# A change to a kernel

A Trainium2 kernel in raw Bass. Each change is traced through the code before it is run; then its result is given, and at the end why.

## The inputs

From the reference program:

~~~python
D_MODEL = 1024
BATCH = 1
SEQ = 256
DEPTH = 1
CHUNK = 64
Q_BLOCK = 128
POOL_WINDOWS = (2, 4, 8, 16)
N_POOL_GROUPS = len(POOL_WINDOWS)
POOL_GROUP_DIM = D_MODEL // 8
POOL_DIM = N_POOL_GROUPS * POOL_GROUP_DIM
N_HEADS = 8
HEAD_DIM = D_MODEL // 16
V_HEAD_DIM = 2 * HEAD_DIM
QK_DIM = N_HEADS * 2 * HEAD_DIM
V_DIM = N_HEADS * V_HEAD_DIM
IN_DIM = POOL_DIM + 2 * QK_DIM + V_DIM
D_FF = 4 * D_MODEL
N_BRANCHES = 2
EPS = 1e-6
GRID_W = 64
CTX_LEN = 256
MLA_HEADS = 8
MLA_NOPE = 64
MLA_ROPE = 32
MLA_QK = MLA_NOPE + MLA_ROPE
MLA_V = 64
Q_LORA = 384
KV_LORA = 256
NA_HEADS = 8
NA_DIM = 64
NA_WIN_H = 8
NA_WIN_W = 16
MIX_WIDTH = MLA_HEADS * MLA_V + NA_HEADS * NA_DIM
Q_COLS = Q_LORA + NA_HEADS * NA_DIM
KV_COLS = KV_LORA + MLA_ROPE + 2 * NA_HEADS * NA_DIM
N_GROUPS = 4
EXPERTS_PER_GROUP = 4
N_EXPERTS = N_GROUPS * EXPERTS_PER_GROUP
TOP_K_IN_GROUP = 2
D_EXPERT = 512
ROPE_THETA = 10000.0
NORM_EPS = 1e-6
MASK_VALUE = -1e30
_drawn_inputs = setup_inputs
def setup_inputs(seed=0):
    out = dict(first_inputs(seed))
    for name, value in second_inputs(seed + 1).items():
        if name != "x":
            out[name + "_2"] = value
    return out
def setup_inputs(seed=0):
    import zlib
    import numpy as np
    out = dict(_drawn_inputs(seed))
    spreads = {}
    factors = {'b_gate': 8.0,
     'ctx_2': 3.628,
     'b_mod_2': 5.407,
     'norm_attn_g_2': 8.0,
     'norm_ffn_g_2': 8.0,
     'q_a_norm_g_2': 8.0,
     'kv_a_norm_g_2': 8.0,
     'w_uq_2': 4.327,
     'na_rel_bias_2': 8.0,
     'b_router_group_2': 8.0,
     'b_router_expert_2': 31.8,
     'final_norm_g_2': 9.056}
    for name, (base, spread) in spreads.items():
        noise = np.random.default_rng([zlib.crc32(name.encode()), seed]).standard_normal(out[name].shape)
        drawn = base * np.exp(spread * noise) if base else spread * noise
        out[name] = __import__('jax').numpy.asarray(drawn.astype(out[name].dtype))
    for name, factor in factors.items():
        out[name] = (out[name] * factor).astype(out[name].dtype)
    return out
~~~

## The kernel

This version passes the check below. Parts that the changes do not touch are left out, as marked.

~~~python
from contextlib import ExitStack
import numpy as np
import concourse.bass as bass
from concourse import mybir
F32 = mybir.dt.float32
F32R = mybir.dt.float32r
ALU = mybir.AluOpType
ACT = mybir.ActivationFunctionType
AX = mybir.AxisListType
P = 128
S = 256
ST = S // P
D = 1024
KD = D // P
NB = 512
EPS = 1e-6
HEADS = 8
# ... lines 18 to 26 left out
GRID_W, WIN_W = 64, 16
# ... lines 28 to 31 left out
BIG = -1e30
PIECE = 1024
N_PIECES = 5
N_RAW = 4
X_AT, B_AT, C_AT, D_AT, E_AT, G_AT, T_AT, M_AT, Z_AT = 0, 2048, 4096, 6144, 8192, 10240, 14336, 16384, 17408
ARENA = 18432
K_IDENT, K_DIST, K_SLOPE = 0, 128, 640
K_TRI, K_IOTA, K_ROPE, K_COLMASK, K_ONES = 128, 640, 768, 832, 896
K_COLS, K_SEL = 1664, 1792
K_MHALF = 1922
K_MODROWS = 1024
K_LAM = 1986
COLS = [("g_mix", 8), ("g_ffn", 8), ("norm_attn_g", 8), ("pool_scale", 4), ("g_q", 1), ("g_k", 1),
        ("g_sub", 1), ("q_a_g", 3), ("kv_a_g", 2), ("c", 8), ("c_ctx", 8)]
COL0, _at = {}, 0
for _n, _w in COLS:
    COL0[_n] = _at
    _at += _w
N_COLS = _at
def mod_units(*chunks):
    return [("w_mod", n, 8, 512, 1) for n in chunks]
def block_one_units():
    t = []
    t += [("w_in", n, 8, 512, 1) for n in range(7)]
    t += [("w_gate", n, 8, 512, 1) for n in range(4)]
# ... lines 57 to 96 left out
class Halves:
    def __init__(self, view, at, nk, toks):
        self.view, self.at, self.nk, self.toks = view, at, nk, toks
        self.h, self.l = view(at, nk, toks), view(at + nk * toks, nk, toks)
# ... lines 101 to 106 left out
    def lo_span(self, k, n):
        return self.view(self.at + (self.nk + k) * self.toks, n * self.toks)
SHARING = {
    "turned": (("hT", 4), ("q", 4), ("k", 4), ("yaT", 4), ("mT", 4), ("h2", 4), ("hid", 16), ("hxT", 4), ("nk", 4),
# ... lines 111 to 117 left out
    "scored": (("na", 16), ("ml", 16)), "peaks": (("na", 16), ("ml", 16)), "probs": (("na", 16), ("ml", 16)),
# ... lines 119 to 121 left out
    "moved": (("u", 2), ("v", 4), ("nk", 4), ("nv", 4), ("nkT", 4), ("nq", 2), ("nqT", 4), ("qm", 4), ("q2T", 4)),
# ... lines 123 to 134 left out
class Shared:
    def __init__(self, nc, ctx, dram):
# ... lines 137 to 139 left out
        self.whi = sb("weights_hi", N_PIECES * PIECE, F32R)
        self.wlo = sb("weights_lo", N_PIECES * PIECE, F32R)
        self.R = sb("split_arena", 12800, F32R)
        self.arena_x, self.arena = sb("arena_x", B_AT), sb("arena", ARENA - D_AT)
        self.K = sb("constants", 2048)
        self.stats = sb("stats", 1024)
        with nc.sbuf_tensor("arena_middle", [P, D_AT - B_AT], F32) as m:
            self.middle = m
        self.middle_split = ctx.enter_context(nc.sbuf_tensor("arena_middle_split", [P, D_AT - B_AT], F32R))
        self.ps = ctx.enter_context(nc.psum_tensor("psum", [P, 8, NB], F32))
        self.B = [self.ps[:, i, :] for i in range(8)]
# ... lines 151 to 158 left out
    def at(self, name, n):
        return self.sem(name), n + (TURNS[name][1] if name in TURNS else 0)
    def f(self, at, *dims):
        n = int(np.prod(dims))
        first, arena = (0, self.arena_x) if at < B_AT else (B_AT, self.middle) if at < D_AT else (D_AT, self.arena)
        return split_dims(arena[:, at - first:at - first + n], dims)
    def ms(self, at, *dims):
        n = int(np.prod(dims))
        return split_dims(self.middle_split[:, at - B_AT:at - B_AT + n], dims)
# ... lines 168 to 170 left out
    def k(self, at, *dims):
        n = int(np.prod(dims))
        return split_dims(self.K[:, at:at + n], dims)
    def stat(self, n):
        a = self.stats[:, self.stat_at:self.stat_at + n]
        self.stat_at += n
        assert self.stat_at <= 1024
        return a
    def col(self, name, k):
        return self.k(K_COLS + COL0[name] + k, 1)
    def plan_weights(self):
        self.loads, self.pieces, self.first, self.last = [], [], {}, {}
        for name, n, kt, w, chunks in UNITS:
            blocks = [(k, c, (k * chunks + c) * w, w) for k in range(kt) for c in range(chunks)]
            per = PIECE // w if chunks == 1 else chunks
            cut = [blocks[i:i + per] for i in range(0, len(blocks), per)]
            self.first[name, n] = len(self.pieces)
            for i in range(0, len(cut), 2):
                pair = cut[i:i + 2]
                c0 = pair[0][0][2]
                self.loads.append(Load(name, n, c0, pair[-1][-1][2] + w))
                for bl in pair:
                    self.pieces.append(Piece(len(self.loads) - 1, bl[0][2] - c0, len(bl) * w,
# ... lines 194 to 199 stand in the diff
        return self.raw[:, r0:r0 + pc.cols]
    def hi_piece(self, j):
        at = (j % N_PIECES) * PIECE
        return self.whi[:, at:at + self.pieces[j].cols]
    def lo_piece(self, j):
        at = (j % N_PIECES) * PIECE
        return self.wlo[:, at:at + self.pieces[j].cols]
    def mod_place(self, n):
        s = n if n < 4 else n - 4
        tile = self.f(Z_AT + NB, NB) if n < 4 else self.f(Z_AT + NB * (s // 3), NB) if s < 6 else self.k(K_MODROWS, NB)
        return tile, 32 * (s % 3)
    def place(self):
        f, r, k = self.f, self.r, self.k
        self.ident, self.minus_half = k(K_IDENT, P), k(K_MHALF, 62)
        self.x = f(X_AT, ST, D)
        self.mod_f = self.stat(64).rearrange("p (k two) -> p k two", two=2)
        self.cs = r(11776, KD, P)
        self.silu_c = self.stat(16)
        self.lam_sums, self.lam_exp = self.stat(2), self.stat(2)
        self.slopes, self.dist = r(4096, HEADS, P), r(5120, ST, S)
        self.neg_lam, self.sub_gain = k(K_LAM, 1), k(K_LAM + 1, 1)
        self.norms = []
        for name, width, over in (("mix", 2, D), ("q", 32, 64), ("k", 32, 64), ("o0", 4, P), ("o1", 4, P), ("o2", 4, P),
                                  ("o3", 4, P), ("ffn", 2, D), ("ctx", 2, D), ("attn2", 2, D), ("kv", TT, KV_LORA),
                                  ("ql", 2, Q_LORA), ("ffn2", 2, D), ("final", 2, D)):
            self.norms.append((name, self.stat(width), self.stat(width), self.stat(width), over))
        self.ss = {n[0]: n[1] for n in self.norms}
        self.rs = {n[0]: n[3] for n in self.norms}
        self.rank = {n[0]: i + 1 for i, n in enumerate(self.norms)}
        self.xn, self.xn_scratch = f(B_AT, ST, D), f(C_AT, ST, D)
        self.hT = Halves(r, 0, KD, S)
        self.pool_m, self.grp_w, self.mix = f(G_AT + 2048, 4, ST, S), f(E_AT, 4, P), f(E_AT + 512, 4, S)
        self.U = f(G_AT, ST, NB)
        self.ypT = Halves(r, 8192, 4, S)
        self.sqs = [f(T_AT + 512 * i, NB) for i in range(2)]
        self.zq, self.zk = f(B_AT, ST, D), f(C_AT, ST, D)
        self.qT, self.kT, self.v = f(D_AT, HEADS, S), f(E_AT, HEADS, S), f(B_AT, ST, D)
        self.gz, self.gb = f(G_AT, ST, 2048), f(Z_AT, NB)
        self.prob = [f(T_AT + 512 * i, 2, S) for i in range(3)]
        self.aT = [f(T_AT + 1536 + 256 * i, ST, P) for i in range(2)]
        self.o_sq = f(M_AT, 2, NB)
        self.neg_max, self.sums, self.inv = self.stat(32), self.stat(32), self.stat(32)
        self.o_all = f(C_AT, ST, D)
        self.yaT = Halves(r, 4096, KD, S)
        self.merged, self.part = f(B_AT, ST, D), f(C_AT, ST, D)
        self.mT = Halves(r, 0, KD, S)
        self.xn2, self.xn2_scratch = f(C_AT, ST, D), f(B_AT, ST, D)
        self.h2 = Halves(r, 0, KD, S)
        self.hid = [f(D_AT + 1024 * i, ST, NB) for i in range(2)]
        self.hidT = [Halves(r, 4096 + 2048 * i, 4, S) for i in range(2)]
        self.xc, self.xc_scratch, self.hc = f(E_AT, ST, D), f(G_AT, ST, D), f(G_AT, KD, S)
        self.scale_c, self.scale_x = self.stat(8), self.stat(8)
        self.xn3, self.xn3_scratch = f(B_AT, ST, D), f(G_AT + 2048, ST, D)
# ... lines 253 to 255 left out
        self.nk, self.nkT, self.nv = f(D_AT, TT, NB), f(E_AT, 4, TT * P), f(G_AT, TT, NB)
        self.kvT = Halves(r, 9728, 2, TT * P)
        self.zql, self.nq, self.nqT = f(B_AT, ST, Q_LORA), f(B_AT + 768, ST, NB), f(G_AT + 2048, 4, S)
        self.qlT = Halves(r, 8192, 3, S)
        self.rope = k(K_ROPE, ST, 2, 16)
        self.mixed = f(B_AT, ST, D)
# ... lines 262 to 265 left out
        self.attend_stats = {n: [self.stat(16) for _ in range(4)] for n in ("na", "ml")}
        self.qm = f(T_AT, ST, HEADS * QK)
        self.qh = self.qm.rearrange("p t (h d) -> p t h d", h=HEADS)
        self.vm, self.k2T, self.q2T = f(E_AT, TT, NB), f(G_AT, HEADS, TT * P), f(D_AT, HEADS, S)
        self.kfull = [f(T_AT + 4 * QK * i, 4, QK) for i in range(4)]
        self.g1 = f(M_AT, D)
        self.m2T = Halves(r, 0, KD, S)
        self.shift2, self.scale2, self.gain2, self.g2 = (f(G_AT + D * i, D) for i in range(4))
        self.out_part = [f(T_AT + NB * t, NB) for t in range(ST)]
        self.h, self.h_scratch = f(B_AT, ST, D), f(C_AT, ST, D)
        self.H_hi, self.H_lo = r(0, ST, D), r(2048, ST, D)
        self.hrT = Halves(r, 4096, KD, S)
        self.wr, self.wr_hi, self.wr_lo = f(E_AT, KD, 20), r(10240, KD, 20), r(10400, KD, 20)
        self.br, self.lg, self.lgT = f(E_AT + 160, 20), f(E_AT + 192, ST, 20), f(E_AT + 1024, S)
        self.small_at = E_AT + 256
# ... lines 281 to 287 left out
        self.X = [Halves(r, 4096, KD, 2 * P), Halves(self.ms, B_AT, KD, 2 * P)]
        self.Y = [r(8192 + D * i, D) for i in range(2)]
        self.ehT = Halves(r, 10240, 4, P)
        self.silu = [f(D_AT + NB * i, NB) for i in range(2)]
        self.eh = [f(D_AT + 1024 + NB * i, NB) for i in range(2)]
        self.weight = self.stat(N_EXPERTS)
        self.y_banks = [(t, c, self.B[(2, 3, 6, 7)[2 * t + c]]) for t in range(ST) for c in range(2)]
        self.y, self.fin, self.final_gain = f(T_AT, ST, D), f(D_AT, ST, D), f(G_AT, D)
        self.fin_scratch = lambda t: f(G_AT + (1 + t) * D, D)
        self.slot2 = self.stat(2 * N_EXPERTS).rearrange("p (t e) -> p t e", t=ST)
        self.over_weight = self.stat(1)
        self.over_X, self.over_Y = f(M_AT, KD, P), f(M_AT + D, D)
# ... lines 300 to 302 left out
    def small(self, *dims):
        v = self.f(self.small_at, *dims)
        self.small_at += int(np.prod(dims))
        assert self.small_at <= E_AT + 1024
        return v
ATTEND = [(h, t) for h in range(HEADS) for t in range(ST)]
# ... lines 309 to 314 left out
def hi_splitter(act, g):
    state = {"next": 0}
    def hi_to(end):
        for j in range(state["next"], min(end, len(g.pieces))):
            pc = g.pieces[j]
            if j >= N_PIECES:
                act.wait_ge(*g.at("piece_used", j - N_PIECES + 1))
            if j == 0 or g.pieces[j - 1].load != pc.load:
                act.wait_ge(*g.at(f"raw_{pc.load % N_RAW}", 16 * (pc.load // N_RAW + 1)))
            act.activation(g.hi_piece(j), g.raw_piece(j), ACT.Copy).then_inc(g.sem("hi_ready"), 1)
        state["next"] = max(state["next"], min(end, len(g.pieces)))
    return hi_to
def lo_splitter(dve, g):
    state = {"next": 0}
    def lo_to(end):
        for j in range(state["next"], min(end, len(g.pieces))):
# ... lines 331 to 333 left out
        state["next"] = max(state["next"], min(end, len(g.pieces)))
# ... lines 335 to 339 left out
def gemm(pe, g, name, n, lhs, tiles, out, k0=0, first=True, last=True):
# ... lines 341 to 356 left out
        for k, c, at, w in g.pieces[j].blocks:
# ... lines 358 to 361 left out
def mod_row_out(act, g, n, acc):
    tile, base = g.mod_place(n)
    act.wait_ge(*g.at("piece_used", g.last["w_mod", n] + 1))
    act.activation(tile[base:base + 4, :], acc[base:base + 4, :], ACT.Copy).then_inc(g.sem("mod_row"), 1)
# ... lines 366 to 382 left out
def turn(pe, g, name, src, nk, tiles, banks, made=0):
    per = NB // (tiles * P)
    for n, j in enumerate(range(0, nk, per)):
        b, ks = banks[n % len(banks)], range(j, min(j + per, nk))
# ... lines 387 to 393 left out
def turned_hi(act, g, name, dst, nk, tiles, banks, scale=None, made=0):
    width, per = tiles * P, NB // (tiles * P)
    for n, j in enumerate(range(0, nk, per)):
        b, ks = banks[n % len(banks)], range(j, min(j + per, nk))
        act.wait_ge(*g.at(name + "_turned", made + n + 1))
        if scale is None:
            m = act.activation(dst.hi_span(j, len(ks)), b[:, 0:len(ks) * width], ACT.Copy)
        else:
            for k in ks:
                m = act.activation(dst.hi_span(k, 1), b[:, (k - j) * width:(k - j + 1) * width], ACT.Copy, scale=scale(k))
        m.then_inc(g.sem(name + "_hi"), 1)
def turned_lo(dve, g, name, dst, nk, tiles, banks, scale=None, made=0):
    width, per = tiles * P, NB // (tiles * P)
    for n, j in enumerate(range(0, nk, per)):
        b, ks = banks[n % len(banks)], range(j, min(j + per, nk))
        dve.wait_ge(*g.at(name + "_hi", made + n + 1))
        if scale is None:
            m = dve.tensor_tensor(dst.lo_span(j, len(ks)), b[:, 0:len(ks) * width],
                                  dst.hi_span(j, len(ks)).bitcast(F32), ALU.subtract)
        else:
            for k in ks:
                m = dve.scalar_tensor_tensor(out=dst.lo_span(k, 1), in0=b[:, (k - j) * width:(k - j + 1) * width],
                                             scalar=scale(k), in1=dst.hi_span(k, 1).bitcast(F32),
# ... lines 417 to 423 left out
def normalise(dve, g, name, src, dst, tiles=ST):
    dve.wait_ge(*g.at("roots", g.rank[name]))
    for t in range(tiles):
        dve.tensor_scalar(dst(t), src(t), g.rs[name][:, t:t + 1], None, ALU.mult).then_inc(g.sem(name + "_normed"), 1)
# ... lines 428 to 435 left out
def tensor_one(pe, g):
    s, B, f = g.sem, g.B, g.f
    two = (0, 1)
# ... lines 439 to 441 left out
    row = mod_gemm(pe, g, 0, B[0])
    next(row)
    next(row)
# ... lines 445 to 473 left out
    def heads(z, name):
        for j in range(0, HEADS, 2):
            for h in (j, j + 1):
                for t in range(ST):
                    at = (h - j) * S + t * P
                    m = pe.transpose(B[4 + j // 2][:, at:at + P], z[:, t, h * P:(h + 1) * P], g.ident)
            m.then_inc(s(name), 1)
    pe.wait_ge(*g.at("q_normed", 2))
    pe.wait_ge(*g.at("yp_lo", 2))
    heads(g.zq, "q_turned")
    pe.wait_ge(*g.at("z_squared", 8))
    project(5, 0)
    pe.wait_ge(*g.at("k_normed", 2))
    pe.wait_ge(*g.at("q_scaled", 4))
    heads(g.zk, "k_turned")
    project(6, 2)
    def gates():
        for n in range(4):
            b = 2 * (n % 2)
            if n < 2:
                pe.wait_ge(*g.at("v_moved", 2 + 2 * n))
            else:
                pe.wait_ge(*g.at("gz", 2 * (n - 1)))
            yield from gemm(pe, g, "w_gate", n, g.hT, two, lambda t, c: B[b + t])
    gate = gates()
    units = [(t, h) for t in range(ST) for h in range(HEADS)]
    pe.wait_ge(*g.at("k_scaled", 4))
    pe.wait_ge(*g.at("v_moved", 4))
    pe.wait_ge(*g.at("attn_consts", 2))
    for u in range(18):
# ... lines 504 to 513 stand in the diff
            m.then_inc(s("scored"), 1)
            next(gate)
        if u >= 2:
            t, h = units[u - 2]
            w, a = g.prob[(u - 2) % 3], g.aT[u % 2]
            pe.wait_ge(*g.at("combined", u - 1))
            if u > 2:
                pe.wait_ge(*g.at("a_out", u - 2))
            for kt in range(t + 1):
                m = pe.transpose(B[6][:, kt * P:(kt + 1) * P], w[:, 0, kt * P:(kt + 1) * P], g.ident)
            m.then_inc(s("a_turned"), 1)
            pe.wait_ge(*g.at("a_out", u - 1))
            if h % 4 == 0 and u > 2:
                pe.wait_ge(*g.at("o_squared", t * 2 + h // 4))
            for kt in range(t + 1):
                m = pe.matmul(B[7][:, (h % 4) * P:(h % 4 + 1) * P], a[:, kt, :], g.v[:, kt, h * P:(h + 1) * P],
                              start=kt == 0, stop=kt == t)
            m.then_inc(s("a_weighed"), 1)
    def turn_attention():
        pe.wait_ge(*g.at("o_normed", 4))
        turn(pe, g, "yaT", lambda t, k: g.o_all[:, t, k * P:(k + 1) * P], KD, ST, [B[4], B[5], B[6]])
    pe.wait_ge(*g.at("gz", 8))
    pe.wait_ge(*g.at("probs", 16))
    with_hooks(gemm(pe, g, "w_bp", 0, g.ypT, two, lambda t, c: B[2 * t + c]), {2: turn_attention})
# ... lines 538 to 594 left out
def scalar_one(act, g, hi_to):
    s, B, f, d = g.sem, g.B, g.f, g.dram
    def after(name, n):
        hi_to(g.last[name, n] + N_PIECES)
    def between(name, n, i):
        hi_to(g.first[name, n] + i + 1 + N_PIECES)
    act.dma_start(g.k(K_COLS, N_COLS), d["cols"]).then_inc(s("consts_in"), 16)
# ... lines 602 to 604 left out
    act.dma_start(g.k(K_DIST, ST, S), d["dist"]).then_inc(s("dist_in"), 16)
    act.dma_start(g.k(K_SLOPE, HEADS, P), d["slopes"]).then_inc(s("slopes_in"), 16)
# ... lines 607 to 609 left out
    act.activation(g.silu_c, g.k(K_COLS + COL0["c"], 16), ACT.Silu).then_inc(s("silu_c"), 1)
    between("w_mod", 0, 1)
    turned_hi(act, g, "hT", g.hT, KD, ST, B[4:8], scale=lambda k: g.col("g_mix", k))
# ... lines 613 to 615 left out
    act.activation(g.lam_exp, g.lam_sums, ACT.Exp).then_inc(s("lam_exp"), 1)
# ... lines 617 to 620 left out
    for t in range(ST):
        act.activation(g.U[:, t, :], B[t], ACT.Copy).then_inc(s("u_moved"), 1)
    def heads_out(turn, n, z, i):
        b = 2 * (turn % 2)
        act.wait_ge(*g.at("piece_used", g.last["w_in", n] + 1))
        for t in range(ST):
            act.activation(z[:, t, i * NB:(i + 1) * NB], B[b + t], ACT.Copy)
            if turn > 1:
                act.wait_ge(*g.at("z_sums", 2 * (turn - 2) + t + 1))
            act.activation(g.sqs[t], B[b + t], ACT.Square).then_inc(s("z_squared"), 1)
    after("w_in", 1)
    heads_out(1, 1, g.zq, 0)
    for part in range(2):
        act.wait_ge(*g.at("grouped_done", part + 1))
        for q in range(2 * part, 2 * part + 2):
            m = act.activation(g.ypT.hi_span(q, 1), B[6 + part][:, (q % 2) * S:(q % 2 + 1) * S], ACT.Copy,
                               scale=g.col("pool_scale", q))
        m.then_inc(s("yp_hi"), 1)
    after("w_in", 2)
    heads_out(2, 2, g.zq, 1)
    after("w_in", 3)
    heads_out(3, 3, g.zk, 0)
    after("w_in", 4)
    heads_out(4, 4, g.zk, 1)
    for i, (n, b) in enumerate(((5, 0), (6, 2))):
        after("w_in", n)
        act.wait_ge(*g.at("piece_used", g.last["w_in", n] + 1))
        act.wait_ge(*g.at("q_turned", 4))
        for t in range(ST):
            act.activation(g.v[:, t, i * NB:(i + 1) * NB], B[b + t], ACT.Copy).then_inc(s("v_moved"), 1)
    units = [(t, h) for t in range(ST) for h in range(HEADS)]
    gate0 = g.first["w_gate", 0]
    act.wait_ge(*g.at("k_turned", 4))
    for u in range(18):
        if u < 16:
            t, h = units[u]
            nk = (t + 1) * P
            act.wait_ge(*g.at("peaks", u + 1))
# ... lines 659 to 665 stand in the diff
        if u >= 2:
            t, h = units[u - 2]
            act.wait_ge(*g.at("a_turned", u - 1))
            if u >= 4:
                act.wait_ge(*g.at("a_weighed", u - 3))
            act.activation(g.aT[u % 2][:, 0:t + 1, :].rearrange("p a b -> p (a b)"), B[6][:, 0:(t + 1) * P],
                           ACT.Copy).then_inc(s("a_out"), 1)
            if h % 4 == 3:
                q = t * 2 + h // 4
                act.wait_ge(*g.at("a_weighed", u - 1))
                act.activation(g.o_all[:, t, (h // 4) * NB:(h // 4 + 1) * NB], B[7], ACT.Copy)
                if q >= 2:
                    act.wait_ge(*g.at("o_sums", q - 1))
                act.activation(g.o_sq[:, q % 2, :], B[7], ACT.Square).then_inc(s("o_squared"), 1)
    act.wait_ge(*g.at("gz", 8))
    for t in range(ST):
        for c in range(2):
            z = g.gz[:, t, c * D:(c + 1) * D]
            act.activation(z, z, ACT.Sigmoid).then_inc(s("gate_open"), 1)
    between("w_bp", 0, 2)
    turned_hi(act, g, "yaT", g.yaT, KD, ST, [B[4], B[5], B[6]], scale=lambda k: g.sub_gain)
# ... lines 687 to 697 left out
    turned_hi(act, g, "h2", g.h2, KD, ST, B[1:4], scale=lambda k: g.col("g_ffn", k))
# ... lines 699 to 715 left out
    for n in range(8):
# ... lines 717 to 719 left out
        if n == 7:
# ... lines 721 to 723 left out
            for c in range(2):
                act.activation(g.r(4096 + c * D, D), f(G_AT + c * D, D), ACT.Copy).then_inc(s("hc_hi"), 1)
# ... lines 726 to 730 left out
def vector_one(dve, g, lo_to, chain):
    s, B, f = g.sem, g.B, g.f
    def after(name, n):
        lo_to(g.last[name, n] + N_PIECES)
    def between(name, n, i):
        lo_to(g.first[name, n] + i + 1 + N_PIECES)
# ... lines 737 to 751 left out
    turned_lo(dve, g, "hT", g.hT, KD, ST, B[4:8], scale=lambda k: g.col("g_mix", k))
# ... lines 753 to 755 left out
    dve.tensor_copy(g.slopes, g.k(K_SLOPE, HEADS, P)).then_inc(s("attn_consts"), 1)
    dve.wait_ge(*g.at("dist_in", 16))
    dve.tensor_copy(g.dist, g.k(K_DIST, ST, S)).then_inc(s("attn_consts"), 1)
# ... lines 759 to 763 left out
    dve.tensor_reduce(g.lam_sums, prod, AX.X, ALU.add).then_inc(s("lam_sums"), 1)
    dve.wait_ge(*g.at("lam_exp", 1))
    chain.step(dve.tensor_tensor(g.neg_lam, g.lam_exp[:, 1:2], g.lam_exp[:, 0:1], ALU.subtract))
    chain.step(dve.tensor_scalar(g.sub_gain, g.col("g_sub", 0), 1.0 - LAMBDA_INIT, None, ALU.mult))
    chain.settle()
    chain.step(dve.tensor_scalar(g.neg_lam, g.neg_lam, 1.0, -LAMBDA_INIT, ALU.mult, ALU.add))
    after("w_in", 0)
    def segment_sums(turn, name, i):
        for t in range(ST):
            dve.wait_ge(*g.at("z_squared", 2 * (turn - 1) + t + 1))
            dve.tensor_reduce(g.ss[name][:, t * 16 + i * 8:t * 16 + i * 8 + 8],
                              g.sqs[t].rearrange("p (s c) -> p s c", s=8), AX.X, ALU.add).then_inc(s("z_sums"), 1)
    def normalise_heads(name, z):
        dve.wait_ge(*g.at("roots", g.rank[name]))
        for t in range(ST):
            zt = z[:, t, :].rearrange("p (s c) -> p s c", s=16)
            rb = g.rs[name][:, t * 16:t * 16 + 16].unsqueeze(2).to_broadcast([P, 16, 64])
            dve.tensor_tensor(zt, zt, rb, ALU.mult).then_inc(s(name + "_normed"), 1)
    def heads_out(turned, dst, gain, extra, name):
        for j in range(4):
            dve.wait_ge(*g.at(turned, j + 1))
            dve.tensor_scalar(dst[:, 2 * j:2 * j + 2, :].rearrange("p a b -> p (a b)"), B[4 + j], g.col(gain, 0), extra,
                              ALU.mult, ALU.mult).then_inc(s(name), 1)
    after("w_in", 1)
    segment_sums(1, "q", 0)
    for part in range(2):
        dve.wait_ge(*g.at("mixed_done", part + 1))
        dve.tensor_copy(g.mix[:, 2 * part:2 * part + 2, :].rearrange("p a b -> p (a b)"),
                        B[4 + part]).then_inc(s("mix_scaled"), 1)
    for part in range(2):
        dve.wait_ge(*g.at("yp_hi", part + 1))
        for q in range(2 * part, 2 * part + 2):
            m = dve.scalar_tensor_tensor(out=g.ypT.lo_span(q, 1), in0=B[6 + part][:, (q % 2) * S:(q % 2 + 1) * S],
                                         scalar=g.col("pool_scale", q), in1=g.ypT.hi_span(q, 1).bitcast(F32),
                                         op0=ALU.mult, op1=ALU.subtract)
        m.then_inc(s("yp_lo"), 1)
    after("w_in", 2)
    segment_sums(2, "q", 1)
    between("w_in", 3, 1)
    normalise_heads("q", g.zq)
    after("w_in", 3)
    segment_sums(3, "k", 0)
    after("w_in", 4)
    segment_sums(4, "k", 1)
    heads_out("q_turned", g.qT, "g_q", 64 ** -0.5, "q_scaled")
    between("w_in", 5, 1)
    normalise_heads("k", g.zk)
    after("w_in", 5)
    heads_out("k_turned", g.kT, "g_k", 1.0, "k_scaled")
    after("w_in", 6)
    units = [(t, h) for t in range(ST) for h in range(HEADS)]
    gate0 = g.first["w_gate", 0]
    def gates_out(n):
        b = 2 * (n % 2)
        dve.wait_ge(*g.at("piece_used", g.last["w_gate", n] + 1))
        dve.wait_ge(*g.at("gate_bias", 16 * (n + 1)))
        for t in range(ST):
            dve.tensor_tensor(g.gz[:, t, n * NB:(n + 1) * NB], B[b + t], g.gb, ALU.add).then_inc(s("gz"), 1)
    def normalise_o(q):
        z = g.o_all[:, q // 2, (q % 2) * NB:(q % 2 + 1) * NB].rearrange("p (s c) -> p s c", s=4)
        dve.wait_ge(*g.at("roots", g.rank[f"o{q}"]))
        dve.tensor_tensor(z, z, g.rs[f"o{q}"].unsqueeze(2).to_broadcast([P, 4, P]), ALU.mult).then_inc(s("o_normed"), 1)
    for u in range(18):
        if u < 16:
            t, h = units[u]
# ... lines 829 to 835 stand in the diff
            chain.settle()
            chain.step(dve.tensor_tensor(iv[:, 1:2], iv[:, 1:2], g.neg_lam, ALU.mult))
            chain.settle()
            chain.step(dve.tensor_scalar(w[:, 0, 0:nk], w[:, 0, 0:nk], iv[:, 0:1], None, ALU.mult))
            chain.settle()
            dve.scalar_tensor_tensor(out=w[:, 0, 0:nk], in0=w[:, 1, 0:nk], scalar=iv[:, 1:2], in1=w[:, 0, 0:nk],
                                     op0=ALU.mult, op1=ALU.add).then_inc(s("combined"), 1)
        if u % 4 == 0 and 0 < u:
            gates_out(u // 4 - 1)
        if u < 16:
            lo_to(gate0 + u + (N_PIECES if u % 4 == 3 else N_PIECES + 1))
        if u >= 2 and units[u - 2][1] % 4 == 3:
            q = (u - 2) // 4
            dve.wait_ge(*g.at("o_squared", q + 1))
            dve.tensor_reduce(g.ss[f"o{q}"], g.o_sq[:, q % 2, :].rearrange("p (s c) -> p s c", s=4), AX.X,
# ... lines 851 to 855 left out
    turned_lo(dve, g, "yaT", g.yaT, KD, ST, [B[4], B[5], B[6]], scale=lambda k: g.sub_gain)
# ... lines 857 to 864 left out
    for c in range(2):
        for t in range(ST):
            pt, mg = g.part[:, t, c * NB:(c + 1) * NB], g.merged[:, t, c * NB:(c + 1) * NB]
            dve.tensor_tensor(pt, B[4 + 2 * t + c], g.gz[:, t, D + c * NB:D + (c + 1) * NB], ALU.mult).then_inc(s("branch_out"), 1)
# ... lines 869 to 886 left out
    turned_lo(dve, g, "h2", g.h2, KD, ST, B[1:4], scale=lambda k: g.col("g_ffn", k))
# ... lines 888 to 911 left out
    gain = g.k(K_COLS + COL0["norm_attn_g"], 8)
    for which, scale in ((1, g.scale_c), (0, g.scale_x)):
        chain.step(dve.scalar_tensor_tensor(out=scale, in0=g.mod_f[:, 8:16, which], scalar=1.0, in1=gain,
# ... lines 915 to 939 left out
def gpsimd_one(pool, g):
# ... lines 941 to 970 left out
    for dst, name in ((g.tri, "tri"), (g.iota, "iota"), (g.rope, "rope"), (g.colmask, "col_mask")):
        pool.dma_start(dst, d[name]).then_inc(s("late_in"), 16)
    pool.dma_start(g.xc, d["ctx"].rearrange("(t q) d -> q t d", q=P)).then_inc(s("ctx_in"), 16)
    gpsimd_roots(pool, g, "ctx", "ctx_sums", 2)
def attend_tensor(pe, g, kind, scores, values, background):
    s, B = g.sem, g.B
    for u in range(18):
# ... lines 978 to 982 left out
        next(background, None)
# ... lines 984 to 1003 left out
def attend_scalar(act, g, kind, scale, background):
    s, B = g.sem, g.B
    _, neg, sums, _ = g.attend_stats[kind]
    for u in range(18):
        if u < 16:
            h, t = ATTEND[u]
            at = t * HEADS + h
# ... lines 1011 to 1013 left out
            act.activation(g.wide[u % 2], B[u % 2], ACT.Exp, bias=neg[:, at:at + 1], scale=scale,
                           accum_out=sums[:, at:at + 1]).then_inc(s(kind + "_probs"), 1)
        next(background, None)
        if 1 <= u <= 16 and by_scalar(u - 1):
# ... lines 1018 to 1021 left out
            act.activation(g.wideT[v % 2].rearrange("p a b -> p (a b)"), B[2 + v % 2],
                           ACT.Copy).then_inc(s(kind + "_probT_scalar"), 1)
def attend_vector(dve, g, kind, scale, col0, background, chain):
    s, B = g.sem, g.B
    peak, neg, sums, inv = g.attend_stats[kind]
    for u in range(18):
        if u < 16:
            h, t = ATTEND[u]
            at = t * HEADS + h
            dve.wait_ge(*g.at(kind + "_scored", u + 1))
            chain.step(dve.tensor_reduce(peak[:, at:at + 1], B[u % 2], AX.X, ALU.max))
            chain.settle()
            dve.tensor_scalar(neg[:, at:at + 1], peak[:, at:at + 1], -scale, None, ALU.mult).then_inc(s(kind + "_peaks"), 1)
        next(background, None)
# ... lines 1036 to 1045 left out
    for t in range(ST):
        o = g.mixed[:, t, col0:col0 + NB].rearrange("p (h d) -> p h d", h=HEADS)
        iv = inv[:, t * HEADS:(t + 1) * HEADS].unsqueeze(2).to_broadcast([P, HEADS, 64])
        dve.tensor_tensor(o, B[6 + t].rearrange("p (h d) -> p h d", h=HEADS), iv, ALU.mult).then_inc(s(kind + "_out"), 1)
# ... lines 1050 to 1054 left out
def tensor_two(pe, g):
    s, B, f = g.sem, g.B, g.f
    two, every = (0, 1), tuple(range(TT))
# ... lines 1058 to 1075 left out
    both = both_streams(g)
# ... lines 1077 to 1086 left out
    for j in range(4):
        for t in every:
            m = pe.transpose(B[4 + j][:, t * P:(t + 1) * P], g.nk[:, t, j * P:(j + 1) * P], g.ident)
# ... lines 1090 to 1163 left out
    row = mod_gemm(pe, g, 10, B[0])
    next(row)
# ... lines 1166 to 1203 left out
def scalar_two(act, g, hi_to):
    s, B, f = g.sem, g.B, g.f
    def after(name, n):
        hi_to(g.last[name, n] + N_PIECES)
# ... lines 1208 to 1215 left out
    for k in range(KD):
        act.wait_ge(*g.at("hxT_affine", k + 1))
        act.activation(g.hxT.hi_span(k, 1), g.affine(k), ACT.Copy).then_inc(s("hxT_hi"), 1)
# ... lines 1219 to 1221 left out
    for t in range(TT):
        act.activation(g.kvl[:, t, :], B[t][:, 0:KV_LORA + ROPE], ACT.Copy)
# ... lines 1224 to 1228 left out
    for t in range(TT):
        act.activation(g.nk[:, t, :], B[4 + t], ACT.Copy).then_inc(s("nk_moved"), 1)
    done("w_in2v", 0)
    for t in range(TT):
        act.activation(g.nv[:, t, :], B[t], ACT.Copy).then_inc(s("nv_moved"), 1)
    for j in range(4):
        act.wait_ge(*g.at("nk_turned", j + 1))
        act.activation(g.nkT[:, j, :], B[4 + j], ACT.Copy).then_inc(s("nkT_moved"), 1)
    turned_hi(act, g, "kvT", g.kvT, 2, TT, B[4:6], scale=lambda k: g.col("kv_a_g", k))
    done("w_in2q", 0)
    for t in range(ST):
        act.activation(g.zql[:, t, :], B[t][:, 0:Q_LORA], ACT.Copy)
# ... lines 1241 to 1243 left out
    for t in range(ST):
        act.activation(g.nq[:, t, :], B[2 + t], ACT.Copy, scale=64 ** -0.5).then_inc(s("nq_moved"), 1)
    for j in range(4):
        act.wait_ge(*g.at("nq_turned", j + 1))
        act.activation(g.nqT[:, j, :], B[4 + j][:, 0:S], ACT.Copy).then_inc(s("nqT_moved"), 1)
    turned_hi(act, g, "qlT", g.qlT, 3, ST, B[0:2], scale=lambda k: g.col("q_a_g", k))
# ... lines 1250 to 1252 left out
    for t in range(ST):
        for c in range(2):
            act.activation(g.qm[:, t, c * 4 * QK:(c + 1) * 4 * QK], B[2 * t + c][:, 0:4 * QK],
                           ACT.Copy).then_inc(s("qm_moved"), 1)
    for j in range(4):
        act.wait_ge(*g.at("q2_turned", j + 1))
        act.activation(g.q2T[0:QK, 2 * j:2 * j + 2, :].rearrange("p a b -> p (a b)"), B[4 + j % 2][0:QK, :],
                       ACT.Copy).then_inc(s("q2T_moved"), 1)
    for n in range(2):
        done("w_ukv", n)
        for t in range(TT):
# ... lines 1264 to 1266 left out
            act.activation(g.kfull[t][:, :, 0:NOPE], src[:, :, 0:NOPE], ACT.Copy).then_inc(s("k_nope"), 1)
            act.activation(g.vm[:, t, n * 256:(n + 1) * 256].rearrange("p (h d) -> p h d", h=4), src[:, :, NOPE:P],
                           ACT.Copy).then_inc(s("vm_out"), 1)
    def mods():
        for n in (8, 9):
            for j in range(3):
                hi_to(g.first["w_mod", n] + j + 1 + N_PIECES)
# ... lines 1274 to 1279 left out
            act.activation(g.g1[:, (n - 8) * NB:(n - 7) * NB], B[5], ACT.Copy).then_inc(s("spread_out"), 1)
# ... lines 1281 to 1286 left out
    hi_to(g.first["w_mod", 10] + 1 + N_PIECES)
    for n in (6, 7):
        act.wait_ge(*g.at("spread", n - 3))
        act.activation(g.shift2[:, (n - 6) * NB:(n - 5) * NB], B[n - 5], ACT.Copy).then_inc(s("spread_out"), 1)
# ... lines 1291 to 1295 left out
    for t in range(ST):
        act.activation(g.H_hi[:, t, :], g.h[:, t, :], ACT.Copy).then_inc(s("H_hi"), 1)
    hi_to(g.first["w_mod", 11] + N_PIECES)
    mod_row_out(act, g, 11, B[2])
    for n in (10, 11):
        act.wait_ge(*g.at("spread", n - 3))
        act.activation(g.g2[:, (n - 10) * NB:(n - 9) * NB], B[n - 10], ACT.Copy).then_inc(s("spread_out"), 1)
def vector_two(dve, g, lo_to, chain):
    s, B, f = g.sem, g.B, g.f
    def after(name, n):
        lo_to(g.last[name, n] + N_PIECES)
# ... lines 1307 to 1310 left out
    for c in range(2):
        dve.wait_ge(*g.at("hc_hi", c + 1))
        dve.tensor_tensor(g.hcT.lo_span(4 * c, 4), f(G_AT + c * D, D), g.hcT.hi_span(4 * c, 4).bitcast(F32),
# ... lines 1314 to 1331 left out
    turned_lo(dve, g, "kvT", g.kvT, 2, TT, B[4:6], scale=lambda k: g.col("kv_a_g", k))
# ... lines 1333 to 1335 left out
    turned_lo(dve, g, "qlT", g.qlT, 3, ST, B[0:2], scale=lambda k: g.col("q_a_g", k))
# ... lines 1337 to 1353 left out
    for t in range(ST):
        cos, sin = (g.rope[:, t, i, :].unsqueeze(1).to_broadcast([P, HEADS, 16]) for i in range(2))
        rotate(g.qh[:, t, :, NOPE:NOPE + 16], g.qh[:, t, :, NOPE + 16:QK], cos, sin,
               [f(M_AT + 512 * t + 128 * i, HEADS, 16) for i in range(4)]).then_inc(s("q_rotated"), 1)
# ... lines 1358 to 1370 left out
    def mods():
        for n in (8, 9):
            for j in range(3):
                lo_to(g.first["w_mod", n] + j + 1 + N_PIECES)
# ... lines 1375 to 1392 left out
    lo_to(g.first["w_mod", 10] + 1 + N_PIECES)
# ... lines 1394 to 1420 left out
    lo_to(g.first["w_mod", 11] + N_PIECES)
    small = g.small
    wide = lambda v: v.unsqueeze(2).to_broadcast([P, ST, 4])
    def peak_of(v):
        top, eq, cum, first = small(ST), small(ST, 4), small(ST, 5), small(ST, 4)
        chain.settle()
        chain.step(dve.tensor_reduce(top, v, AX.X, ALU.max))
# ... lines 1428 to 1446 left out
    chain.step(dve.tensor_reduce(es, prod.rearrange("p t g e -> p t e g"), AX.X, ALU.add))
# ... lines 1448 to 1451 left out
    chain.step(dve.tensor_reduce(gs, ex, AX.X, ALU.add))
# ... lines 1453 to 1484 left out
    chain.step(dve.tensor_reduce(g.most, B[3][:, 128:128 + N_EXPERTS], AX.X, ALU.max))
    chain.settle()
    dve.tensor_copy(g.most_int, g.most).then_inc(s("most_known"), 1)
def scalar_router(act, g):
    for i, (src, dst) in enumerate(g.router_softmax):
        act.wait_ge(*g.at("router_diff", i + 1))
        act.activation(dst, src, ACT.Exp).then_inc(g.sem("router_exp"), 1)
def gpsimd_two(pool, g):
# ... lines 1493 to 1498 left out
    for h in range(HEADS):
# ... lines 1500 to 1513 left out
def expert_rows(g, n):
    x, rows = g.X[n // 2 % 2], Halves(g.r, 0, 1, P)
# ... lines 1516 to 1519 left out
    s, B = g.sem, g.B
    one = (0,)
# ... lines 1522 to 1563 left out
        more = pair < N_EXPERTS // 2
# ... lines 1565 to 1606 left out
def scalar_moe(act, g, hi_to, overflow):
    s, B = g.sem, g.B
    def between(name, n, i):
        hi_to(g.first[name, n] + i + 1 + N_PIECES)
    def after(name, n):
        hi_to(g.last[name, n] + N_PIECES)
    def gathered_hi(pair, part, b):
# ... lines 1614 to 1616 left out
        act.activation(g.X[pair % 2].hi_span(2 * part, 2), b, ACT.Copy).then_inc(s("x_hi"), 1)
    def choice_out(n, b):
        act.wait_ge(*g.at("choice_turned", n + 1))
        act.activation(g.weight[:, n:n + 1], b[:, S:S + 1], ACT.Copy)
        if n >= 4:
            act.wait_ge(*g.at("scattered", 2 * (n // 2 - 2) + 2))
        act.activation(g.SelT[n // 2 % 2][n % 2].rearrange("p a b -> p (a b)"), b[:, 0:S],
                       ACT.Copy).then_inc(s("choice_out"), 1)
    def hid_hi(n, b):
        turned_hi(act, g, "eh", g.ehT, 4, 1, [b], made=n)
    def down_hi(n):
# ... lines 1628 to 1631 left out
        for c in range(2):
            act.activation(g.Y[0][:, c * NB:(c + 1) * NB], B[4 + c], ACT.Copy).then_inc(s("Y_hi"), 1)
    hi_to(g.first["wg", 0] + N_PIECES)
# ... lines 1635 to 1641 left out
        more = pair < N_EXPERTS // 2
# ... lines 1643 to 1667 left out
def vector_moe(dve, g, lo_to, overflow):
    s, B = g.sem, g.B
    def between(name, n, i):
        lo_to(g.first[name, n] + i + 1 + N_PIECES)
    def after(name, n):
        lo_to(g.last[name, n] + N_PIECES)
# ... lines 1674 to 1683 left out
    def gathered_lo(pair, part, b):
        dve.wait_ge(*g.at("x_hi", 4 * pair + part + 1))
        x = g.X[pair % 2]
# ... lines 1687 to 1696 left out
    lo_to(g.first["wg", 0] + N_PIECES)
# ... lines 1698 to 1701 left out
        more = pair < N_EXPERTS // 2
# ... lines 1703 to 1745 left out
    s, B = g.sem, g.B
# ... lines 1747 to 1786 left out
def scalar_over(act, g):
    s, B = g.sem, g.B
    for n in range(N_EXPERTS):
        for half in range(2):
            act.wait_ge(*g.at("over_gathered", 2 * n + half + 1))
            act.activation(g.over_X[:, 4 * half:4 * half + 4, :].rearrange("p a b -> p (a b)"), B[4 + half],
                           ACT.Copy).then_inc(s("over_x"), 1)
        act.wait_ge(*g.at("over_turned", n + 1))
        act.activation(g.over_weight, B[0][:, S:S + 1], ACT.Copy)
        act.activation(g.over_selT.rearrange("p a b -> p (a b)"), B[0][:, 0:S], ACT.Copy).then_inc(s("over_choice"), 1)
# ... lines 1797 to 1799 left out
        act.activation(g.over_hidT.rearrange("p a b -> p (a b)"), B[4], ACT.Copy).then_inc(s("over_hidT"), 1)
        act.wait_ge(*g.at("over_down", n + 1))
        act.activation(g.over_Y[:, 0:NB], B[4], ACT.Copy)
        act.activation(g.over_Y[:, NB:D], B[5], ACT.Copy).then_inc(s("over_y"), 1)
# ... lines 1804 to 1806 left out
    s, B = g.sem, g.B
# ... lines 1808 to 1844 left out
def scalar_program(act, g):
# ... lines 1846 to 1850 left out
    hi_to = hi_splitter(act, g)
    scalar_one(act, g, hi_to)
    scalar_two(act, g, hi_to)
    scalar_router(act, g)
    scalar_moe(act, g, hi_to, overflow)
# ... lines 1856 to 1878 left out
        at = (i % N_RAW) * 2 * PIECE
# ... lines 1880 to 1888 left out
def shape_constants():
    f = np.float32
# ... lines 1891 to 1893 left out
    sel = np.zeros((P, 130), f)
# ... lines 1895 to 1903 left out
    slopes = np.array([2.0 ** (-8.0 * (i + 1) / HEADS) for i in range(HEADS)], dtype=f)
    out["slopes"] = np.ascontiguousarray((np.eye(P, dtype=f)[:, None, :] * slopes[None, :, None]).astype(f))
    m = np.zeros((4, S, S), f)
# ... lines 1907 to 1914 left out
    ang = np.concatenate([(t // GRID_W).astype(f)[:, None] * freq, (t % GRID_W).astype(f)[:, None] * freq], axis=-1)
    rope = np.stack([np.cos(ang), np.sin(ang)]).astype(f)
    out["rope"] = np.ascontiguousarray(rope.reshape(2, ST, P, half).transpose(2, 1, 0, 3))
    col = np.arange(GRID_W)
    start = np.clip(col - WIN_W // 2, 0, GRID_W - WIN_W)
    inside = (col[None, :] >= start[:, None]) & (col[None, :] < start[:, None] + WIN_W)
# ... lines 1921 to 1923 left out
    return out
def by_chunk(w, n):
    k, cols = w.shape
    return np.ascontiguousarray(w.reshape(k // P, P, cols // n, n).transpose(2, 1, 0, 3)).reshape(cols // n, P, -1)
def by_rows(w, rows):
    k, cols = w.shape
    return np.ascontiguousarray(w.reshape(k // rows, rows // P, P, cols).transpose(0, 2, 1, 3)).reshape(k // rows, P, -1)
def lay_out(a):
    o = dict(shape_constants())
    o["x"] = a["x"][0]
    col = lambda v: v.reshape(-1, P).T
    vectors = {"g_mix": a["g_mix"][0], "g_ffn": a["g_ffn"][0], "norm_attn_g": a["norm_attn_g_2"][0],
               "pool_scale": a["pool_scale"][0], "g_q": np.concatenate([a["g_q"][0]] * 2), "g_k": np.concatenate([a["g_k"][0]] * 2),
               "g_sub": a["g_sub"][0], "q_a_g": a["q_a_norm_g_2"][0], "kv_a_g": a["kv_a_norm_g_2"][0],
               "c": a["c_2"][0], "c_ctx": a["c_ctx_2"]}
    o["cols"] = np.ascontiguousarray(np.concatenate([col(vectors[n]) for n, _ in COLS], axis=1))
    o["lambda_rows"] = a["lambda_qk"][0].reshape(1, 256)
    o["b_gate"] = a["b_gate"][0].reshape(1, -1)
    o["b_mod"] = a["b_mod_2"][0].reshape(12, NB)
    o["w_grp"] = np.ascontiguousarray(a["w_pool_grp"][0].transpose(1, 0, 2))
    o["w_in"] = by_chunk(a["w_in"][0], 512)
    o["w_gate"] = by_chunk(a["w_gate"][0], 512)
    o["w_bp"] = by_rows(a["w_branch_pool"][0], 512)
    o["w_ba"] = by_rows(a["w_branch_attn"][0], 512)
    o["w_out"] = by_chunk(a["w_out"][0], 512)
    o["w_up"] = by_chunk(a["w_up"][0], 512)
# ... lines 1950 to 1966 left out
    o["norm_ffn_g"] = a["norm_ffn_g_2"][0].reshape(1, D)
    o["final_g"] = a["final_norm_g_2"].reshape(1, D)
    o["w_router"] = np.ascontiguousarray(np.concatenate([a["w_router_group_2"][0], a["w_router_expert_2"][0]], axis=1)
                                         .reshape(KD, P, 20).transpose(1, 0, 2))
    o["b_router"] = np.concatenate([a["b_router_group_2"][0], a["b_router_expert_2"][0]]).reshape(1, 20)
# ... lines 1972 to 1974 left out
    tiles = [np.concatenate([rows[:, :, 7 - r:11 - r].reshape(HEADS, GRID_W, S) for r in (2 * t, 2 * t + 1)], axis=1)
             for t in range(ST)]
    o["rel_rows"] = np.ascontiguousarray(np.stack(tiles, axis=2))
    return {k: v if v.dtype == np.float32 and v.flags.c_contiguous else np.ascontiguousarray(v) for k, v in o.items()}
BROADCAST = ("lambda_rows", "b_gate", "norm_ffn_g", "final_g", "b_router")
def build(nc, arrays):
# ... lines 1981 to 1987 left out
    with ExitStack() as ctx:
        g = Shared(nc, ctx, dram)
        g.out = nc.dram_tensor("out", [S, D], F32, kind="ExternalOutput").ap().rearrange("(t q) d -> q t d", q=P)
# ... lines 1991 to 2006 left out
def kernel(**inputs):
# ... lines 2008 to 2013 left out
    return r.results[0]["out"].reshape(1, S, D)
~~~

## The check

Each version is built for the chip and then run in the instruction-level simulator with its race detector on. The run must end, and the outputs must be finite and agree with the reference within bounds. A version can fail by a data race, a semaphore race, a deadlock, NaN or inf, wrong values, a read of memory that it has not written, or a refusal by the build. The simulator fills memory that was never written with NaN and refuses most reads of bytes that still belong to an earlier tile.

## Change 1, to the kernel above

~~~diff
--- before.py
+++ after.py
@@ -194,6 +194,8 @@
                                              [(k, c, at - bl[0][2], w) for k, c, at, w in bl]))
                 self.loads[-1].last = len(self.pieces) - 1
             self.last[name, n] = len(self.pieces) - 1
+    def pair_of(self, bank):
+        return bank.rearrange("p (i c) -> p i c", i=2)
     def raw_piece(self, j):
         pc = self.pieces[j]
         r0 = (pc.load % N_RAW) * 2 * PIECE + pc.raw0
@@ -504,10 +506,10 @@
         if u < 16:
             t, h = units[u]
             nk = (t + 1) * P
-            if u > 0:
-                pe.wait_ge(*g.at("probs", u))
+            if u > 1:
+                pe.wait_ge(*g.at("probs", u - 1))
             for i in range(2):
-                o = B[4 + i][:, 0:nk]
+                o = B[4 + u % 2][:, i * S:i * S + nk]
                 pe.matmul(o, g.qT[64 * i:64 * i + 64, h, t * P:(t + 1) * P], g.kT[64 * i:64 * i + 64, h, 0:nk],
                           start=True, stop=False)
                 m = pe.matmul(o, g.slopes[:, h, :], g.dist[:, t, 0:nk], start=False, stop=True)
@@ -659,7 +661,7 @@
             if u >= 3:
                 act.wait_ge(*g.at("a_turned", u - 2))
             for i in range(2):
-                m = act.activation(g.prob[u % 3][:, i, 0:nk], B[4 + i][:, 0:nk], ACT.Exp,
+                m = act.activation(g.prob[u % 3][:, i, 0:nk], B[4 + u % 2][:, i * S:i * S + nk], ACT.Exp,
                                    bias=g.neg_max[:, 2 * u + i:2 * u + i + 1], accum_out=g.sums[:, 2 * u + i:2 * u + i + 1])
             m.then_inc(s("probs"), 1)
             hi_to(gate0 + u + (N_PIECES if u % 4 == 3 else N_PIECES + 1))
@@ -829,7 +831,7 @@
             nk = (t + 1) * P
             w, iv = g.prob[u % 3], g.inv[:, 2 * u:2 * u + 2]
             dve.wait_ge(*g.at("scored", u + 1))
-            dve.tensor_reduce(g.neg_max[:, 2 * u:2 * u + 2], g.ps[:, 4:6, 0:nk], AX.X, ALU.max,
+            dve.tensor_reduce(g.neg_max[:, 2 * u:2 * u + 2], g.pair_of(B[4 + u % 2])[:, :, 0:nk], AX.X, ALU.max,
                               negate=True).then_inc(s("peaks"), 1)
             dve.wait_ge(*g.at("probs", u + 1))
             chain.step(dve.reciprocal(iv, g.sums[:, 2 * u:2 * u + 2]))
~~~

### Trace

1. The hunks in order.
 - New `pair_of(bank)`: views a 512-column bank as [128, 2, 256].
 - `tensor_one`: the wait before unit u goes from `probs >= u` (u > 0) to `probs >= u - 1` (u > 1). The output moves from `B[4 + i][:, 0:nk]` to `B[4 + u % 2][:, i * S:i * S + nk]`.
 - `scalar_one`: the Exp reads the same new slice.
 - `vector_one`: the max reads `pair_of(B[4 + u % 2])[:, :, 0:nk]` in place of `ps[:, 4:6, 0:nk]`.

2. Shapes. Units 0 to 7 have t=0, nk=128: columns 0:128 and 256:384. Units 8 to 15 have nk=256: 0:256 and 256:512. The end is column 512, exactly one 2 KiB bank. The max reads [128, 2, nk], reduces the last axis and writes two columns at `2 * u`, in i order. Writer, max and Exp name the same columns, so no unwritten column is read.

3. Does reuse of a bank overtake its readers? Unit 0 uses bank 4 and unit 1 bank 5, both without a probs wait. Unit 2 returns to bank 4 after `probs >= 1`, which is unit 0's second Exp. Unit 9 takes bank 5 after probs 8, unit 7's last read. Unit 15 waits for 14, unit 13's. The increment is on the i=1 Exp, and the i=0 Exp precedes it on a strict FIFO engine. The max of the same unit precedes both through `peaks >= u + 1`. Reuse is covered.

4. What about the first two trips? Banks 4 to 7 hold the transposed k heads. `pe.wait_ge(*g.at("k_scaled", 4))` follows the four `heads_out` reads of `B[4 + j]`. That covers bank 5 at unit 1 as well as bank 4 at unit 0.

5. Can two engines meet in one bank? While DVE and ACT handle unit u in bank 4+u%2, PE may write unit u+1 in the other. PE reaches unit u+2 only after `probs >= u + 1`. DVE's next max needs `scored >= u + 2` and comes after its own wait on `probs >= u + 1`. No same-bank pair is left unordered.

6. Accumulation bits. Per unit the order is q0 start, slopes stop, q1 start, slopes stop. q1's start clears the whole bank's bits, including those of columns 0:nk, but not the data. Group 0 has already received its last addition, so nothing later adds there. The Trainium skill's PSUM page says that two groups open at once in the same bank × quadrant cannot both use `first_mm`; here they run one after the other. The second slopes matmul finds q1's bits set and adds.

7. Row tiles. `qT[64 * i:64 * i + 64]` puts q0 on rows 0-63 and q1 on rows 64-127, and both now write one bank. Is this the collision between different row tiles? Between them stands `g.slopes[:, h, :]` with 128 rows, occupying both row halves. The Trainium skill's TensorE page has matmuls start and complete in program order, and overlap comes from disjoint row groups. The full-height matmul shares rows with q0 and with q1, so the two halves are not adjacent. q1 of u and q0 of u+1 use different banks and also have a slopes matmul between them. A checker that ignored the intervening matmul could still object; that remains the main doubt.

8. Did the looser wait protect anything else? PE at u writes B6 after `combined >= u - 1` and `a_out >= u - 2`; B7 follows `a_out >= u - 1` and, at group edges, `o_squared`. The prob slot u%3 is rewritten by ACT after `a_turned >= u - 2`, the transpose of unit u-3. Neither relied on `probs >= u`.

9. Gates and weights. PE may run a unit earlier, but gate n=2 at u=8 still waits `gz >= 2`, and n=3 at u=12 `gz >= 4`. Those come from DVE at u=4 and u=8. Splitters refill only after `piece_used`. A weaker threshold adds no edge to a wait cycle. The body of `gemm` is left out, but its call is unchanged.

10. After the loop, `probs >= 16` precedes the `w_bp` gemm, and its hook overwrites banks 4, 5 and 6 after `o_normed`. Every Exp is finished by then. Each semaphore touched still has one incrementing engine.

11. Weighing: sizes, reuse and accumulation hold. The riskiest new access is q1's row-64 write into q0's bank, closed by the full-height `g.slopes` matmul between them. The forecast is a pass, with a bank conflict as the residual risk.

Verdict before the run: it passes the check (chance of passing: 83 in 100).

### Result

The version failed with a data race.

~~~text
PsumBankConflict: PSUM bank conflict (core 0): PE WRITE(psum) and the earlier PE WRITE(psum) both use PSUM bank 4, partitions 0-31, and nothing orders them: the earlier instruction is PE instruction #417 and engine PE is only synchronized with PE instructions through #416. PSUM collision: two Tensor Engine matmuls from different row tiles (stationary operands at SBUF partitions 0 and 64, tiling mode 64x128) write the same PSUM bank quadrant (partitions 0-127 and 0-127) without ordering. The PE array runs different row tiles of one tiling mode concurrently; on trn2 this is NRT error 1004 (PSUM_COLLISION) at 4 or more fp32 columns per matmul and silently wrong sums at 1-2 columns.
Prior Instruction I-5400 :  PE Matmult wait:S[attn_consts]>=2 out=[dt.float32@psum_set+2048:[[4096, 128], [1, 128]]] in=[dt.float32@arena_set+2048:[[12288, 64], [1, 128]], dt.float32@arena_set:[[12288, 64], [1, 128]]] start_tensor_calc=True stop_tensor_calc=False tile_size=(64, 128) tile_position=(0, 0) 
Current Instruction I-5402 :  PE Matmult out=[dt.float32@psum_set+2304:[[4096, 128], [1, 128]]] in=[dt.float32@arena_set+788480:[[12288, 64], [1, 128]], dt.float32@arena_set+786432:[[12288, 64], [1, 128]]] start_tensor_calc=True stop_tensor_calc=False tile_size=(64, 128) tile_position=(64, 0) 
~~~

## Trying a fix

Step 7 named this risk and dismissed it: I-5400 is unit 0's q0 (rows 0-63, bank 4, PE #417), I-5402 its q1 (rows 64-127). To the checker the `g.slopes` matmul between gives queue order only. q1 can wait for group 0's completion; `scored` can carry that wait, keeping one bank per unit.

~~~diff
--- before.py
+++ after.py
@@ -510,9 +510,11 @@
                 pe.wait_ge(*g.at("probs", u - 1))
             for i in range(2):
+                if i == 1:
+                    pe.wait_ge(*g.at("scored", 2 * u + 1))
                 o = B[4 + u % 2][:, i * S:i * S + nk]
                 pe.matmul(o, g.qT[64 * i:64 * i + 64, h, t * P:(t + 1) * P], g.kT[64 * i:64 * i + 64, h, 0:nk],
                           start=True, stop=False)
                 m = pe.matmul(o, g.slopes[:, h, :], g.dist[:, t, 0:nk], start=False, stop=True)
-            m.then_inc(s("scored"), 1)
+                m.then_inc(s("scored"), 1)
             next(gate)
         if u >= 2:
@@ -831,5 +833,5 @@
             nk = (t + 1) * P
             w, iv = g.prob[u % 3], g.inv[:, 2 * u:2 * u + 2]
-            dve.wait_ge(*g.at("scored", u + 1))
+            dve.wait_ge(*g.at("scored", 2 * u + 2))
             dve.tensor_reduce(g.neg_max[:, 2 * u:2 * u + 2], g.pair_of(B[4 + u % 2])[:, :, 0:nk], AX.X, ALU.max,
                               negate=True).then_inc(s("peaks"), 1)
~~~

q1 starts only after group 0's slopes matmul, and hence q0, has completed. Reuse by unit u+2 is ordered through `scored`, `peaks` and `probs`. The count now ends at 32; the printed vector wait moves to `2 * u + 2`, so the max still follows both groups. PE waits only for its own earlier increment, so no cycle arises. The remaining risk is a left-out user of `scored` that still expects 16, which looks unlikely. Chance of passing: 87 in 100.

The patched version passed the check.

The pass confirms that a wait on group 0's `scored` increment before q1 removes the fault. It does not show whether a chip would collide without the wait, despite the full-height matmul between the two writes, since the version without it was not run on a chip. The patch cures the fault and keeps one alternating bank per unit. It adds a wait on PE between group 0 and q1 in every unit. An increment on q0 alone was not tried, nor was any left-out use of `scored` read.

## Why change 1 failed

The rule is on the PSUM page of the Trainium skill: different row tiles may not access one PSUM bank at the same time, and software has to synchronise them. Before the change, `B[4 + i]` gave each row tile its own bank.

Whether a chip collides despite the intervening full-height matmul was not run.

The trace in hindsight. Step 7 found the exact pair and then closed it wrongly: "The full-height matmul shares rows with q0 and with q1, so the two halves are not adjacent." That non-adjacency orders the two writes was assumed. The TensorE page of the Trainium skill gives program order for starts and ends, but it also describes one matmul's drain overlapping the next one's fill. The checker counted a completion wait, which the loop lacked between `i` = 0 and `i` = 1 and which the patched version adds.

Step 5's "No same-bank pair is left unordered" is too wide: it tested pairs of different engines only. Step 11 rested the pass on step 7's inference, although step 7 had named the checker's likely objection. The counts in steps 2 to 4, 6 and 8 hold.

To carry over. When a change packs matmul outputs into one PSUM bank quadrant, compare the start partitions of their stationary operands: different row tiles of one tiling mode need separate banks or quadrants, or real synchronisation, such as a wait on a semaphore that the earlier group increments. An unsynchronised full-height matmul between them did not satisfy this checker.
